# A change to a kernel

A Trainium2 kernel in Tile for eight cores. Each change is traced through the code before it is run; then its result is given, and at the end why.

## The inputs

From the reference program:

~~~python
D_MODEL = 1024
BATCH = 1
SEQ = 512
DEPTH = 2
HEAD_DIM = 64
N_SB_HEADS = 12
SB_WIDTH = N_SB_HEADS * HEAD_DIM
N_MEM_HEADS = 4
MEM_WIDTH = N_MEM_HEADS * HEAD_DIM
MEM_TOKENS = 256
MIX_WIDTH = SB_WIDTH + MEM_WIDTH
POOL_WINDOWS = (2, 4, 8, 16)
N_POOL_GROUPS = len(POOL_WINDOWS)
POOL_WIDTH = SB_WIDTH
POOL_GROUP = POOL_WIDTH // N_POOL_GROUPS
D_FF = -(-8 * D_MODEL // (3 * 256)) * 256
SB_BLOCK = 128
N_A_LAYERS = DEPTH // 2
N_B_LAYERS = DEPTH - N_A_LAYERS
EPS = 1e-6
kernel_name = "yoco_pool_stickbreak_hybrid"
_drawn_inputs = setup_float32
def setup_float32(seed: int = 0) -> dict:
    key = jax.random.key(0)
    ks = jax.random.split(key, 24)
    f32 = jnp.float32
    out_gain = (2.0 * DEPTH) ** -0.5
    def w(k, shape, fan_in, gain=1.0):
        return jax.random.normal(k, shape, f32) * (gain * fan_in ** -0.5)
    def g(k, shape):
        return 1.0 + 0.05 * jax.random.normal(k, shape, f32)
    na, nb = N_A_LAYERS, N_B_LAYERS
    return {
        "x": jax.random.normal(ks[0], (BATCH, SEQ, D_MODEL), f32),
        "mem": jax.random.normal(ks[1], (BATCH, MEM_TOKENS, D_MODEL), f32),
        "mem_norm": g(ks[2], (D_MODEL,)),
        "a_norm_mix": g(ks[3], (na, D_MODEL)),
        "a_w_in": w(ks[4], (na, D_MODEL, MIX_WIDTH), D_MODEL),
        "a_w_group": w(ks[5], (na, N_POOL_GROUPS, POOL_GROUP, POOL_GROUP), POOL_GROUP),
        "a_scale": g(ks[6], (na, POOL_WIDTH)),
        "a_w_mem_kv": w(ks[7], (na, D_MODEL, 2 * MEM_WIDTH), D_MODEL),
        "a_w_out": w(ks[8], (na, MIX_WIDTH, D_MODEL), MIX_WIDTH, out_gain),
        "a_norm_ffn": g(ks[9], (na, D_MODEL)),
        "a_w_gu": w(ks[10], (na, D_MODEL, 2 * D_FF), D_MODEL),
        "a_w_down": w(ks[11], (na, D_FF, D_MODEL), D_FF, out_gain),
        "kv_norm": g(ks[12], (D_MODEL,)),
        "w_kv": w(ks[13], (D_MODEL, 2 * SB_WIDTH), D_MODEL),
        "b_norm_mix": g(ks[14], (nb, D_MODEL)),
        "b_w_q": w(ks[15], (nb, D_MODEL, MIX_WIDTH), D_MODEL),
        "b_w_mem_kv": w(ks[16], (nb, D_MODEL, 2 * MEM_WIDTH), D_MODEL),
        "b_w_out": w(ks[17], (nb, MIX_WIDTH, D_MODEL), MIX_WIDTH, out_gain),
        "b_norm_ffn": g(ks[18], (nb, D_MODEL)),
        "b_w_gu": w(ks[19], (nb, D_MODEL, 2 * D_FF), D_MODEL),
        "b_w_down": w(ks[20], (nb, D_FF, D_MODEL), D_FF, out_gain),
        "final_norm": g(ks[21], (D_MODEL,)),
    }
def setup_float32(seed=0):
    import zlib
    import numpy as np
    out = dict(_drawn_inputs(seed))
    spreads = {}
    factors = {'mem_norm': 8.0,
     'a_norm_mix': 3.14,
     'a_scale': 2.838,
     'a_norm_ffn': 2.81,
     'kv_norm': 4.167,
     'b_norm_mix': 8.0,
     'b_norm_ffn': 3.206}
    for name, (base, spread) in spreads.items():
        noise = np.random.default_rng([zlib.crc32(name.encode()), seed]).standard_normal(out[name].shape)
        drawn = base * np.exp(spread * noise) if base else spread * noise
        out[name] = __import__('jax').numpy.asarray(drawn.astype(out[name].dtype))
    for name, factor in factors.items():
        out[name] = (out[name] * factor).astype(out[name].dtype)
    return out
def setup_inputs():
    return {k: jnp.asarray(v).astype(jnp.bfloat16) for k, v in setup_float32(0).items()}
~~~

## The kernel

This version passes the check below. Parts that the changes do not touch are left out, as marked.

~~~python
import numpy as np
import ml_dtypes
from concourse import mybir
import concourse.bass as bass
BF = mybir.dt.bfloat16
F32 = mybir.dt.float32
HF = mybir.dt.float16
ALU = mybir.AluOpType
ACT = mybir.ActivationFunctionType
AXL = mybir.AxisListType
ALL = [list(range(8))]
AX = ("core_a", "core_b", "hbm")
# ... lines 13 to 15 left out
def input_shard_spec():
    return {"a_w_down": (None, AX, None), "b_w_down": (None, AX, None)}
def _tables():
    bf = ml_dtypes.bfloat16
    common = np.zeros((128, 512), np.float32)
    i = np.arange(128)
    common[:, 0:128] = np.eye(128)
    common[:, 128:256] = -(i[:, None] > i[None, :]).astype(np.float32)
    common[:, 256:384] = -1.0
    common[:, 384:512] = 1.0
    band = np.zeros((8, 128, 400), np.float32)
    mask = np.zeros((8, 128, 16), np.float32)
    for c in range(8):
        g, half = c // 2, c % 2
        w = 2 ** (g + 1)
        t = np.arange(256)
        pos = t + 256 * half
        cnt = np.minimum(pos + 1, w)
        full = np.zeros((272, 256), np.float32)
        for tt in range(256):
            for d in range(w):
                src = tt - d
                if pos[tt] - d >= 0:
                    full[src + 16, tt] += 1.0 / cnt[tt]
            full[tt + 16, tt] -= 1.0
        band[c, :, 0:256] = full[16:144]
        band[c, :, 256:384] = full[144:272, 128:256]
        band[c, 0:16, 384:400] = full[0:16, 0:16]
        q = 16 * c + np.arange(16)
        mask[c] = np.where(i[:, None] < q[None, :], 0.0, NEG)
    return common.astype(bf), band.astype(bf), mask.astype(bf)
def kernel(tc, ins, outs):
    nc = tc.nc
    common_np, band_np, mask_np = _tables()
    common_d = nc.inline_tensor(common_np, name="tbl_common")
    band_d = nc.inline_tensor(band_np, name="tbl_band")
    mask_d = nc.inline_tensor(mask_np, name="tbl_mask")
    V, S, PE, G = nc.vector, nc.scalar, nc.tensor, nc.gpsimd
    def after(dma, inst):
        if inst is not None:
            tc.add_manual_dep(
                dma.ins,
                inst.ins.name,
                mybir.DependencyInfo(mybir.DependencyClass.Sync, mybir.DependencyReason.DATA),
                reason="hold a load back",
            )
    with (
        tc.sbuf_pool(name="wts", bufs=1) as wp,
        tc.sbuf_pool(name="act", bufs=1) as ap,
        tc.sbuf_pool(name="tmp", bufs=2) as tp,
        tc.psum_pool(name="pb", bufs=6) as pb,
        tc.psum_pool(name="psm", bufs=2) as psm,
    ):
        S.preload_act_table_set("natural_log_exp_and_others")
        pid = nc.sync.partition_id()
        grp = pid // 2
        half = pid % 2
        ld = nc.sync.dma_start
        com = wp.tile([128, 512], BF, name="com")
        ident, tri = com[:, 0:128], com[:, 128:256]
        nones, ones = com[:, 256:384], com[:, 384:512]
        vt = wp.tile([64, 128], BF, name="vt")
        V.memset(vt[:], 0.0)
        vecs = ["a_norm_ffn", "kv_norm", "b_norm_mix", "b_norm_ffn", "final_norm"]
        fgb = wp.tile([128, 16], BF, name="fgb")
        x = ins["x"][0]
        front = wp.tile([128, 8192], BF, name="front", tag="wq")
        xt = [front[:, 1024 * t : 1024 * t + 1024] for t in range(2)]
        mt = [front[:, 2048 + 1024 * t : 3072 + 1024 * t] for t in range(2)]
        wkvm = front[:, 4096:6144].rearrange("p (k a n) -> p k a n", k=8, a=4)
        halo = front[0:16, 6144:7168]
        xe = front[0:64, 7168:8192]
        front2 = wp.tile([128, 8192], BF, name="front2", tag="wo")
        win = front2[:, 0:2560].rearrange("p (k n) -> p k n", k=8)
        woa = front2[:, 2560:4608].rearrange("p (t n) -> p t n", t=2)
        wg = wp.tile([96, 2, 192], BF, name="wg")
        band = wp.tile([128, 400], BF, name="band")
        mask = wp.tile([128, 16], BF, name="mask")
        gu = {}
        wd = {}
# ... lines 96 to 128 stand in the diff
            src = ins[f"{nm}_w_gu"][0].rearrange("(k p) (t n) -> p k t n", p=128, t=2)
            for k in range(8):
                after(ld(out=gu[nm][:, k], in_=src[:, k, :, bass.ds(pid * 352, 352)]), dep if k < 4 else dep2)
            ds = ins[f"{nm}_w_down"][0]
# ... lines 133 to 138 stand in the diff
        V.memset(eps[:], EPS)
        fg = wp.tile([128, 16], F32, name="fg")
        V.tensor_copy(fg[:], fgb[:])
        bc = lambda a, shape: a.unsqueeze(len(a.shape)).to_broadcast(shape)
        stat = ap.tile([128, 5], F32, name="stat")
        rst = ap.tile([128, 5], F32, name="rst")
        xT = ap.tile([128, 8, 256], HF, name="xT", tag="drecv0")
        mT = ap.tile([128, 8, 256], HF, name="mT", tag="drecv1")
        hT = ap.tile([128, 8, 16], HF, name="hT")
        def rms_rows(src, rows, col):
            junk = tp.tile([128, 1024], BF, name="junk", bufs=1)
            S.activation(junk[0:rows], src, ACT.Square, accum_out=stat[0:rows, col : col + 1])
            S.activation(rst[0:rows, col : col + 1], stat[0:rows, col : col + 1], ACT.Ln, bias=eps[0:rows], scale=1.0 / 1024)
            S.activation(rst[0:rows, col : col + 1], rst[0:rows, col : col + 1], ACT.Exp, scale=-0.5)
        def flip(src, rows):
            ps = pb.tile([128, 8, rows], BF, name="big")
            sv = src.rearrange("p (j k) -> p k j", k=8)
            for k in range(8):
# ... lines 157 to 167 stand in the diff
            ps = pb.tile([rows, 256], F32, name="big")
            for k in range(8):
                PE.matmul(ps[:], src[:, k, :], win[:, k, 0:256], start=k == 0, stop=k == 7)
            ut = ap.tile([rows, 256], HF, name=f"u{t}")
# ... lines 172 to 199 stand in the diff
        pview = lambda a: a.rearrange("p (b s i) -> p s b i", b=2, s=8)
        def softmax_rows(ps, scale):
            mx = tp.tile([128, 1], F32, name="mx")
            nb = tp.tile([128, 1], F32, name="nb")
            sm = tp.tile([128, 1], F32, name="smx")
            rs = tp.tile([128, 1], F32, name="rsx")
            e = tp.tile([128, 256], F32, name="esm")
            pn = tp.tile([128, 256], HF, name="pn")
            V.tensor_reduce(mx[:], ps, axis=AXL.X, op=ALU.max)
            V.tensor_scalar(nb[:], mx[:], -scale, None, op0=ALU.mult)
            S.activation(e[:], ps, ACT.Exp, bias=nb[:], scale=scale, accum_out=sm[:])
            V.reciprocal(rs[:], sm[:])
# ... lines 212 to 218 stand in the diff
            for j in range(2):
                PE.transpose(pt[:, j, :], pn[:, 128 * j : 128 * j + 128], id16[:])
# ... lines 221 to 227 stand in the diff
        gains = wp.tile([128, 64], F32, name="gains")
        V.tensor_copy(gains[:], vps[:])
        gain = {n: gains[:, 8 * j : 8 * j + 8] for j, n in enumerate(vecs)}
        pT = ap.tile([96, 2, 256], HF, name="pooledT")
        for c in range(2):
            sl = slice(64 + 96 * c, 160 + 96 * c)
            ps = pb.tile([96, 256], F32, name="big")
            PE.matmul(ps[:], u[0][:, sl], band[:, 0:256], start=True, stop=False)
            PE.matmul(ps[:, 128:256], u[1][:, sl], band[:, 256:384], start=False, stop=False)
            PE.matmul(ps[:, 0:16], u[2][:, sl], band[0:16, 384:400], start=False, stop=True)
            V.tensor_copy(pT[:, c, :], ps[:])
        for t, (d0, dn) in enumerate(((0, 128), (128, 64))):
            ps = pb.tile([dn, 256], F32, name="big")
            for c in range(2):
                PE.matmul(ps[:], wg[:, c, d0 : d0 + dn], pT[:, c, :], start=c == 0, stop=c == 1)
            V.tensor_scalar(sview(slab[0:dn, t]), pview(ps[:]), gains[0:dn, 40 + t : 41 + t], None, op0=ALU.mult)
        xsend = ap.tile([128, 8, 8, 32], HF, name="xsend", tag="dsend0")
        pss = [pb.tile([128, 2, 256], F32, name="big") for _ in range(4)]
        for t in range(2):
            for m in range(8):
                PE.matmul(
                    pss[m // 2][:, m % 2, :], woa[:, t, 128 * m : 128 * m + 128], slab[:, t, :],
                    start=t == 0 and m % 2 == 0, stop=t == 1, skip_group_check=True,
                )
        for m in range(0, 8, 2):
            o = xsend[:, :, m : m + 2, :].rearrange("p s m t -> p m s t")
            i = pss[m // 2].rearrange("p m (s t) -> p m s t", s=8)
            if m % 4 == 0:
                S.activation(o, i, ACT.Copy)
            else:
                V.tensor_copy(o, i)
        xrecv = ap.tile([128, 8, 256], HF, name="xrecv")
        with tc.collective(replica_groups=ALL, shared_outs=[xrecv[:]], sems=1, stream="M") as cc:
            inc = cc.remote_dma_broadcast_einops(
# ... lines 262 to 293 stand in the diff
                inc = cc.remote_dma_broadcast_einops(
                    dst[:], h.rearrange("p k t -> p (k t)"), remote_sem=cc.sems[0], repeat="R p f -> S p R f"
# ... lines 296 to 305 stand in the diff
                    for k in range(8):
# ... lines 307 to 313 stand in the diff
                S.activation(e[0:sz], e[0:sz], ACT.Ln, bias=1.0)
                S.activation(e[0:sz], e[0:sz], ACT.Exp, scale=-1.0)
# ... lines 316 to 321 stand in the diff
                for mm_ in range(2):
                    for j, sz in enumerate(FT):
                        PE.matmul(
                            ps[:, mm_, :], wd[nm][0:sz, j, 128 * (m + mm_) : 128 * (m + mm_) + 128], actT[0:sz, j, :], start=j == 0, stop=j == 2
                        )
                o = dsend[:, :, m : m + 2, :].rearrange("p s m t -> p m s t")
                i = ps.rearrange("p m (s t) -> p m s t", s=8)
                if m % 4 == 0:
                    S.activation(o, i, ACT.Copy)
                else:
                    V.tensor_copy(o, i)
            drecv = ap.tile([128, 8, 256], HF, name=f"drecv{nm}{s}", tag=f"drecv{s}")
            with tc.collective(replica_groups=ALL, shared_outs=[drecv[:]], sems=1, stream=s) as cc:
                inc = cc.remote_dma_broadcast_einops(
# ... lines 336 to 380 stand in the diff
            V.memset(t_[:], 0.0)
            qbd.append(t_)
# ... lines 383 to 412 stand in the diff
            with tc.collective(replica_groups=ALL, shared_outs=[kall[s][:]], sems=1, stream=s) as cc:
                inc = cc.remote_dma_broadcast_einops(
                    kall[s][:], ks.rearrange("p i b m -> p (i b m)"), remote_sem=cc.sems[0], repeat="R p f -> S p R f"
                )
# ... lines 417 to 423 stand in the diff
            for m in range(6):
                PE.transpose(ps[:, 128 * m : 128 * m + 128], vT[:, m, :], id16[:])
            vs = ap.tile([32, 768], HF, name=f"vs{s}")
            V.tensor_copy(vs[:], ps[:])
            for b in range(2):
                vall[2 * s + b] = ap.tile([128, 768], HF, name=f"vall{2 * s + b}")
            with tc.collective(replica_groups=ALL, shared_outs=[vall[2 * s][:], vall[2 * s + 1][:]], sems=1, stream=s) as cc:
                inc = 0
                for b in range(2):
                    inc += cc.remote_dma_broadcast_einops(
                        vall[2 * s + b][:], vs[16 * b : 16 * b + 16, :], remote_sem=cc.sems[0], repeat="R p f -> S (R p) f"
                    )
# ... lines 436 to 449 stand in the diff
                    ps[64 * pr : 64 * pr + 64, :], qmb[s][:, pr].rearrange("p a b -> p (a b)"), kTB[:, pr, :], start=True, stop=True
                )
            pn = softmax_rows(ps[:], 0.125)
            pt = psm.tile([128, 2, 128], HF, name="sm")
            for j in range(2):
                PE.transpose(pt[:, j, :], pn[:, 128 * j : 128 * j + 128], id16[:])
            pmT = tp.tile([128, 2, 128], HF, name=f"pmT{s}")
            V.tensor_copy(pmT[:], pt[:])
            ps = psm.tile([128, 2, 64], F32, name="sm")
            for pr in range(2):
                for j in range(2):
                    PE.matmul(
                        ps[:, pr, :], vB[:, j, 2 * pr : 2 * pr + 2, :].rearrange("p a b -> p (a b)"), pmT[:, j, 64 * pr : 64 * pr + 64],
                        start=j == 0, stop=j == 1,
                    )
# ... lines 465 to 470 stand in the diff
                b0 = 1 if kb == nkb - 1 else 0
                nb = 2 - b0
# ... lines 473 to 484 stand in the diff
                    )
                zs.append(z)
                sp = tp.tile([128, 6, nb, 32], F32, name=f"sp{kb}", bufs=1)
                V.tensor_scalar(sp[:], z[:], 40.0, None, op0=ALU.min)
                S.activation(sp[:], sp[:], ACT.Exp)
                S.activation(sp[:], sp[:], ACT.Ln, bias=1.0)
                V.tensor_tensor(sp[:], sp[:], z[:], op=ALU.max)
                spb = tp.tile([128, 6, nb, 32], BF, name=f"spb{kb}", bufs=1)
                V.tensor_copy(spb[:], sp[:])
                sps.append(sp)
                spbs.append(spb)
            for kb in range(nkb):
                z = zs[kb]
                f2 = lambda a: a.rearrange("p a b c -> p (a b c)")
                PE.matmul(f2(z[:]), tri, f2(spbs[kb][:]), start=False, stop=True, skip_group_check=True)
                for k2 in range(kb + 1, nkb):
                    if k2 == nkb - 1:
                        PE.matmul(z[:, :, 1, :], nones, spbs[k2][:, :, 0, :], start=False, stop=True, skip_group_check=True)
                    else:
                        PE.matmul(f2(z[:]), nones, f2(spbs[k2][:]), start=False, stop=True, skip_group_check=True)
                V.tensor_tensor(sps[kb][:], z[:], sps[kb][:], op=ALU.subtract)
                w = tp.tile(list(z.shape), BF, name=f"w{kb}", bufs=1)
                S.activation(w[:], sps[kb][:], ACT.Exp)
                ws.append(w)
            ops = psm.tile([128, 6, 2, 32], F32, name="sm")
# ... lines 510 to 554 stand in the diff
~~~

## The check

Each version is built for the chip and then run in the instruction-level simulator with its race detector on. The run must end, and the outputs must be finite and agree with the reference within bounds. A version can fail by a data race, a semaphore race, a deadlock, NaN or inf, wrong values, a read of memory that it has not written, or a refusal by the build. The simulator fills memory that was never written with NaN and refuses most reads of bytes that still belong to an earlier tile. Tile gives a tile its slot at its first write; tiles of one tag take their slots in the order in which the code first writes them, while other ready work may be reordered; a deadlock over slots is found when the kernel is built.

## Change 1, to the kernel above

~~~diff
--- before.py
+++ after.py
@@ -96,33 +96,34 @@
         pk = lambda w: w.rearrange("(p k) n -> p k n", k=8)
         kp = lambda w: w.rearrange("(k p) n -> p k n", p=128)
         row = lambda nm: ins[nm] if len(ins[nm].shape) == 1 else ins[nm][0]
-        ld(out=xt[0], in_=x[bass.ds(half * 256, 128), :])
-        nc.scalar.dma_start(out=com[:], in_=common_d[:, :])
-        for n, nm in enumerate(("a_norm_mix", "mem_norm")):
-            nc.scalar.dma_start(out=fgb[:, 8 * n : 8 * n + 8], in_=row(nm).rearrange("(p k) -> p k", k=8))
-        ld(out=xt[1], in_=x[bass.ds(half * 256 + 128, 128), :])
-        ld(out=halo, in_=x[bass.ds(half * 240, 16), :])
-        ld(out=win[:, :, 64:320], in_=pk(ins["a_w_in"][0])[:, :, bass.ds(grp * 192, 256)])
-        ld(out=win[:, :, 0:64], in_=pk(ins["a_w_in"][0])[:, :, bass.ds(grp * 64 + 768, 64)])
-        for t in range(2):
-            nc.scalar.dma_start(out=mt[t], in_=ins["mem"][0, 128 * t : 128 * t + 128, :])
-        for nm, o in (("a", 0), ("b", 2)):
+        ld2 = nc.scalar.dma_start
+        for t in range(2):
+            ld(out=mt[t], in_=ins["mem"][0, 128 * t : 128 * t + 128, :])
+        ld2(out=com[:], in_=common_d[:, :])
+        for n, nm in enumerate(("mem_norm", "a_norm_mix")):
+            ld2(out=fgb[:, 8 * n : 8 * n + 8], in_=row(nm).rearrange("(p k) -> p k", k=8))
+        def load_mem_w(nm, o):
             src = pk(ins[f"{nm}_w_mem_kv"][0])
             for j in range(2):
                 ld(out=wkvm[:, :, o + j, :], in_=src[:, :, bass.ds(grp * 64 + 256 * j, 64)])
+        load_mem_w("a", 0)
+        for t in range(2):
+            ld(out=xt[t], in_=x[bass.ds(half * 256 + 128 * t, 128), :])
+        ld(out=halo, in_=x[bass.ds(half * 240, 16), :])
+        ld(out=win[:, :, 0:64], in_=pk(ins["a_w_in"][0])[:, :, bass.ds(grp * 64 + 768, 64)])
+        ld(out=win[:, :, 64:320], in_=pk(ins["a_w_in"][0])[:, :, bass.ds(grp * 192, 256)])
         ld(out=band[:], in_=band_d[bass.ds(pid, 1), :, :].rearrange("o p n -> (o p) n"))
         ld(out=wg[:], in_=ins["a_w_group"][0, bass.ds(grp, 1), :, :].rearrange("o (t p) n -> p (o t) n", p=96))
         ld(out=vt[40:41, :], in_=ins["a_scale"][:, bass.ds(grp * 192, 128)])
         ld(out=vt[41:42, 0:64], in_=ins["a_scale"][:, bass.ds(grp * 192 + 128, 64)])
+        for n, nm in enumerate(vecs):
+            ld(out=vt[8 * n : 8 * n + 8, :], in_=row(nm).rearrange("(k p) -> k p", p=128))
         wo_src = ins["a_w_out"][0]
         ld(out=woa[:, 0, :], in_=wo_src[bass.ds(grp * 192, 128), :])
         ld(out=woa[0:64, 1, :], in_=wo_src[bass.ds(grp * 192 + 128, 64), :])
         ld(out=woa[64:128, 1, :], in_=wo_src[bass.ds(grp * 64 + 768, 64), :])
         for kb in range(4):
             ld(out=xe[16 * kb : 16 * kb + 16, :], in_=x[bass.ds(pid * 16 + 128 * kb, 16), :])
-        for n, nm in enumerate(vecs):
-            ld(out=vt[8 * n : 8 * n + 8, :], in_=row(nm).rearrange("(k p) -> k p", p=128))
-        ld(out=mask[:], in_=mask_d[bass.ds(pid, 1), :, :].rearrange("o p n -> (o p) n"))
         def load_ffn(nm, dep=None, dep2=None):
             gu[nm] = wp.tile([128, 8, 2, 352], BF, name=f"gu{nm}")
             wd[nm] = wp.tile([128, 3, 1024], BF, name=f"wd{nm}")
@@ -133,6 +134,8 @@
             after(ld(out=wd[nm][:, 0:2, :], in_=ds[0:256, :].rearrange("(j p) n -> p j n", p=128)), dep2)
             after(ld(out=wd[nm][0:96, 2, :], in_=ds[256:352, :]), dep2)
         load_ffn("a")
+        load_mem_w("b", 2)
+        ld(out=mask[:], in_=mask_d[bass.ds(pid, 1), :, :].rearrange("o p n -> (o p) n"))
         id16 = wp.tile([128, 128], HF, name="id16")
         G.tensor_copy(id16[:], ident)
         eps = wp.tile([128, 1], F32, name="eps")
@@ -157,11 +160,31 @@
                 PE.transpose(ps[:, k, :], sv[:, k, :], ident[0:rows, 0:rows])
             return ps
         for t in range(2):
+            ps = flip(mt[t], 128)
+            V.tensor_tensor(mT[:, :, 128 * t : 128 * t + 128], ps[:], bc(fg[:, 0:8], [128, 8, 128]), op=ALU.mult)
+            rms_rows(mt[t], 128, 2 + t)
+        def mem_kv(dst, o, pool, nm):
+            for t in range(2):
+                ps = pool.tile([128, 128], F32, name=nm)
+                for k in range(8):
+                    PE.matmul(
+                        ps[:], mT[:, k, 128 * t : 128 * t + 128], wkvm[:, k, o : o + 2].rearrange("p a b -> p (a b)"),
+                        start=k == 0, stop=k == 7,
+                    )
+                S.activation(dst[:, t, :], ps[:], ACT.Copy, scale=rst[:, 2 + t : 3 + t])
+        kvs = ap.tile([128, 2, 128], HF, name="kvs")
+        mem_kv(kvs, 0, psm, "sm")
+        kTa = ap.tile([64, 256], HF, name="kTa")
+        ps = psm.tile([64, 256], HF, name="sm")
+        for t in range(2):
+            PE.transpose(ps[:, 128 * t : 128 * t + 128], kvs[:, t, 0:64], id16[:])
+        V.tensor_copy(kTa[:], ps[:])
+        for t in range(2):
             ps = flip(xt[t], 128)
-            V.tensor_tensor(xT[:, :, 128 * t : 128 * t + 128], ps[:], bc(fg[:, 0:8], [128, 8, 128]), op=ALU.mult)
+            V.tensor_tensor(xT[:, :, 128 * t : 128 * t + 128], ps[:], bc(fg[:, 8:16], [128, 8, 128]), op=ALU.mult)
             rms_rows(xt[t], 128, t)
         ps = flip(halo, 16)
-        V.tensor_tensor(hT[:], ps[:], bc(fg[:, 0:8], [128, 8, 16]), op=ALU.mult)
+        V.tensor_tensor(hT[:], ps[:], bc(fg[:, 8:16], [128, 8, 16]), op=ALU.mult)
         rms_rows(halo, 16, 4)
         u = []
         for t, (src, rows) in enumerate(((xT[:, :, 0:128], 128), (xT[:, :, 128:256], 128), (hT[:], 16))):
@@ -172,28 +195,11 @@
             col = t if t < 2 else 4
             S.activation(ut[:], ps[:], ACT.Copy, scale=rst[0:rows, col : col + 1])
             u.append(ut)
-        for t in range(2):
-            ps = flip(mt[t], 128)
-            V.tensor_tensor(mT[:, :, 128 * t : 128 * t + 128], ps[:], bc(fg[:, 8:16], [128, 8, 128]), op=ALU.mult)
-            rms_rows(mt[t], 128, 2 + t)
         qT = ap.tile([64, 256], HF, name="qT")
-        ps = psm.tile([64, 256], HF, name="sm")
-        for t in range(2):
-            PE.transpose(ps[:, 128 * t : 128 * t + 128], u[t][:, 0:64], id16[:])
-        V.tensor_copy(qT[:], ps[:])
-        kvs = ap.tile([128, 2, 2, 64], HF, name="kvs")
-        mkvb = ap.tile([128, 2, 128], HF, name="mkvb")
-        for t in range(2):
-            ps = psm.tile([128, 256], F32, name="sm")
-            for k in range(8):
-                PE.matmul(ps[:], mT[:, k, 128 * t : 128 * t + 128], wkvm[:, k].rearrange("p a b -> p (a b)"), start=k == 0, stop=k == 7)
-            S.activation(kvs[:, t].rearrange("p a b -> p (a b)"), ps[:, 0:128], ACT.Copy, scale=rst[:, 2 + t : 3 + t])
-            S.activation(mkvb[:, t, :], ps[:, 128:256], ACT.Copy, scale=rst[:, 2 + t : 3 + t])
-        kTa = ap.tile([64, 256], HF, name="kTa")
-        ps = psm.tile([64, 256], HF, name="sm")
-        for t in range(2):
-            PE.transpose(ps[:, 128 * t : 128 * t + 128], kvs[:, t, 0, :], id16[:])
-        V.tensor_copy(kTa[:], ps[:])
+        for t in range(2):
+            ps = psm.tile([64, 128], HF, name="sm")
+            PE.transpose(ps[:], u[t][:, 0:64], id16[:])
+            V.tensor_copy(qT[:, 128 * t : 128 * t + 128], ps[:])
         slab = ap.tile([128, 2, 256], HF, name="slab")
         prT = ap.tile([128, 2, 256], HF, name="prT")
         sview = lambda a: a.rearrange("p (s b i) -> p s b i", b=2, s=8)
@@ -212,7 +218,7 @@
             V.tensor_scalar(pn[:], e[:], rs[:], None, op0=ALU.mult)
             return pn
         for t in range(2):
-            ps = psm.tile([128, 256], F32, name="sm")
+            ps = pb.tile([128, 256], F32, name="big")
             PE.matmul(ps[:], qT[:, 128 * t : 128 * t + 128], kTa[:], start=True, stop=True)
             pn = softmax_rows(ps[:], 0.125)
             pt = psm.tile([128, 2, 128], HF, name="sm")
@@ -221,7 +227,7 @@
             V.tensor_copy(prT[:, :, 128 * t : 128 * t + 128], pt[:])
         ps = psm.tile([128, 256], F32, name="sm")
         for j in range(2):
-            PE.matmul(ps[64:128, :], kvs[:, j, 1, :], prT[:, j, :], start=j == 0, stop=j == 1)
+            PE.matmul(ps[64:128, :], kvs[:, j, 64:128], prT[:, j, :], start=j == 0, stop=j == 1)
         V.tensor_copy(sview(slab[64:128, 1]), pview(ps[64:128, :]))
         vps = psm.tile([128, 64], BF, name="sm")
         PE.transpose(vps[:], vt[:], ident[0:64, 0:64])
@@ -262,32 +268,40 @@
                 xrecv[:], xsend.rearrange("p s m t -> p s (m t)"), remote_sem=cc.sems[0], rearrange="R p S f -> S p R f"
             )
             cc.wait_inc(cc.sems[0], inc, acquire=[xrecv[:]])
-        mkv_all = ap.tile([128, 8, 256], HF, name="mkv_all")
-        with tc.collective(replica_groups=ALL, shared_outs=[mkv_all[:]], sems=1, stream="M") as cc:
-            inc = cc.remote_dma_broadcast_einops(
-                mkv_all[:], mkvb.rearrange("p a b -> p (a b)"), remote_sem=cc.sems[0], repeat="R p f -> S p R f"
-            )
-            cc.wait_inc(cc.sems[0], inc, acquire=[mkv_all[:]])
-        def norm(s, xT_, gs, tag, dt=HF):
+        def split(xn, nm):
+            hi = ap.tile([128, 256], BF, name=f"hi{nm}", tag=f"hi{nm[-1]}")
+            lo = ap.tile([128, 256], HF, name=f"lo{nm}", tag=f"lo{nm[-1]}")
+            xf = xn.rearrange("p a b -> p (a b)")
+            V.tensor_copy(hi[:], xf)
+            V.tensor_tensor(lo[:], xf, hi[:], op=ALU.subtract)
+            return hi, lo
+        def norm(s, ps_x, gs, nm, dt=HF, keep=True):
             sq = tp.tile([128, 8, 32], BF, name="sq")
-            S.activation(sq[:], xT_[:], ACT.Square)
+            S.activation(sq[:], ps_x[:], ACT.Square)
             ps = psm.tile([128, 32], F32, name="sm")
             for k in range(8):
                 PE.matmul(ps[:], ones, sq[:, k, :], start=k == 0, stop=k == 7)
             r = tp.tile([128, 32], F32, name=f"r{s}")
             S.activation(r[:], ps[:], ACT.Ln, bias=eps[:], scale=1.0 / 1024)
             S.activation(r[:], r[:], ACT.Exp, scale=-0.5)
-            res = []
+            xgs = []
             for j, g in enumerate(gs):
                 xg = tp.tile([128, 8, 32], F32, name=f"xg{j}")
-                V.tensor_tensor(xg[:], xT_[:], bc(gain[g], [128, 8, 32]), op=ALU.mult)
-                h = tp.tile([128, 8, 32], dt, name=f"h{s}{j}{tag}", tag=f"h{s}{j}")
+                V.tensor_tensor(xg[:], ps_x[:], bc(gain[g], [128, 8, 32]), op=ALU.mult)
+                xgs.append(xg)
+            if keep:
+                xn = tp.tile([128, 8, 32], F32, name="xn")
+                V.tensor_copy(xn[:], ps_x[:])
+            res = []
+            for j, xg in enumerate(xgs):
+                h = tp.tile([128, 8, 32], dt, name=f"h{s}{j}{nm}", tag=f"h{s}{j}")
                 V.tensor_tensor(h[:], xg[:], r.unsqueeze(1).to_broadcast([128, 8, 32]), op=ALU.mult)
                 res.append(h)
-            return res
-        def proj(ps_out, w, kslice, rhs_of_k, nk=8):
-            for k in range(nk):
-                PE.matmul(ps_out, w[:, k, kslice], rhs_of_k(k), start=k == 0, stop=k == nk - 1)
+            return res, split(xn, f"{nm}{s}") if keep else None
+        def proj(ps_out, w, kslice, rhs_of_k, first):
+            for k in range(8):
+                mm = PE.matmul(ps_out, w[:, k, kslice], rhs_of_k(k), start=first and k == 0, stop=k == 7, skip_group_check=True)
+            return mm
         def gather_h(s, h, nm):
             dst = ap.tile([128, 8, 256], HF, name=f"hall{nm}{s}", tag=f"hall{s}")
             with tc.collective(replica_groups=ALL, shared_outs=[dst[:]], sems=1, stream=s) as cc:
@@ -296,10 +310,9 @@
                 )
                 cc.wait_inc(cc.sems[0], inc, acquire=[dst[:]])
             return dst
-        def ffn(s, nm, hall):
+        def ffn_up(s, nm, hall, marks):
             actT = ap.tile([128, 3, 256], HF, name=f"actT{nm}{s}", tag=f"actT{s}")
             hv = hall.rearrange("p r (k t) -> p r k t", k=8)
-            marks = []
             for j, sz in enumerate(FT):
                 ps = pb.tile([128, 2, 256], F32, name="big")
                 for t in range(2):
@@ -307,7 +320,7 @@
                         mm = PE.matmul(
                             ps[0:sz, t, :], gu[nm][:, k, t, 128 * j : 128 * j + sz], hv[:, :, k, :], start=k == 0, stop=k == 7
                         )
-                marks.append(mm)
+                marks[f"gu{nm}{s}{j}"] = mm
                 e = tp.tile([128, 256], F32, name="e")
                 V.tensor_scalar(e[0:sz], ps[0:sz, 0, :], -40.0, None, op0=ALU.max)
                 S.activation(e[0:sz], e[0:sz], ACT.Exp, scale=-1.0)
@@ -316,6 +329,8 @@
                 e1 = tp.tile([128, 256], F32, name="e1")
                 V.tensor_tensor(e1[0:sz], e[0:sz], ps[0:sz, 0, :], op=ALU.mult)
                 V.tensor_tensor(actT[0:sz, j, :], e1[0:sz], ps[0:sz, 1, :], op=ALU.mult)
+            return actT
+        def ffn_down(s, nm, actT):
             dsend = ap.tile([128, 8, 8, 32], HF, name=f"dsend{nm}{s}", tag=f"dsend{s}")
             for m in range(0, 8, 2):
                 ps = pb.tile([128, 2, 256], F32, name="big")
@@ -336,45 +351,33 @@
                     drecv[:], dsend.rearrange("p s m t -> p s (m t)"), remote_sem=cc.sems[0], rearrange="R p S f -> S p R f"
                 )
                 cc.wait_inc(cc.sems[0], inc, acquire=[drecv[:]])
-            return drecv, marks
-        def fold(s, drecv, xprev, nm):
+            return drecv
+        def flat(t):
+            return t.rearrange("p a b -> p (a b)")
+        def fold(s, parts, res):
             ps = psm.tile([128, 8, 32], F32, name="sm")
-            for r in range(8):
-                PE.matmul(ps.rearrange("p a b -> p (a b)"), ident, drecv[:, r, :], start=r == 0, stop=r == 7)
-            xn = ap.tile([128, 8, 32], F32, name=f"x{nm}{s}")
-            V.tensor_tensor(xn[:], ps[:], xprev, op=ALU.add)
-            return xn
-        x1, hallA = [], []
-        for s in range(2):
+            terms = [res[0][:], res[1][:]] + parts
+            for n, t in enumerate(terms):
+                mm = PE.matmul(flat(ps), id16[:] if t.dtype == HF else ident, t, start=n == 0, stop=n == len(terms) - 1)
+            return ps, mm
+        marks, xres, hall, drecv = {}, {}, {}, {}
+        def stage_a(s):
             ps = psm.tile([128, 8, 32], F32, name="sm")
             for n in range(4):
-                PE.matmul(
-                    ps.rearrange("p a b -> p (a b)"), ident, xrecv[:, 2 * n + s, :], start=n == 0, stop=False, skip_group_check=True
-                )
+                PE.matmul(flat(ps), id16[:], xrecv[:, 2 * n + s, :], start=n == 0, stop=False, skip_group_check=True)
             own = slice(32 * s, 32 * s + 32)
             for k in range(8):
-                PE.matmul(
+                mm = PE.matmul(
                     ps[:, k, :], xe[own, 128 * k : 128 * k + 128], ident[own, own], start=False, stop=k == 7, skip_group_check=True
                 )
-            xn = ap.tile([128, 8, 32], F32, name=f"x1{s}")
-            V.tensor_copy(xn[:], ps[:])
-            x1.append(xn)
-            (h,) = norm(s, xn, ["a_norm_ffn"], "A")
-            hallA.append(gather_h(s, h, "A"))
-        kTB = ap.tile([128, 2, 256], HF, name="kTB")
-        mv = mkv_all.rearrange("p (g h) (t c) -> p g h t c", h=2, t=2)
-        for pr in range(2):
-            for t in range(2):
-                kk = tp.tile([128, 2, 64], HF, name="kk")
-                V.tensor_copy(kk[:], mv[:, 2 * pr : 2 * pr + 2, 0, t, 0:64])
-                ps = psm.tile([128, 128], HF, name="sm")
-                PE.transpose(ps[:], kk.rearrange("p a b -> p (a b)"), id16[:])
-                V.tensor_copy(kTB[:, pr, 128 * t : 128 * t + 128], ps[:])
-        vB = ap.tile([128, 2, 4, 64], HF, name="vB")
-        for t in range(2):
-            V.tensor_copy(vB[:, t], mv[:, :, 0, t, 64:128])
-        mexp = ap.tile([128, 6, 2, 16], BF, name="mexp")
-        V.tensor_copy(mexp.rearrange("p a b c -> p (a b) c"), mask.unsqueeze(1).to_broadcast([128, 12, 16]))
+            marks[f"x1{s}"] = mm
+            (h,), xres[s] = norm(s, ps, ["a_norm_ffn"], "A")
+            hall[s] = gather_h(s, h, "A")
+        stage_a(0)
+        stage_a(1)
+        wkv = wp.tile([128, 8, 1536], BF, name="wkv")
+        wq = wp.tile([128, 8, 1024], BF, name="wq", tag="wq")
+        wob = wp.tile([128, 8, 1024], BF, name="wob", tag="wo")
         qbd, qmb = [], []
         for s in range(2):
             t_ = ap.tile([128, 6, 2, 2, 16], HF, name=f"qbd{s}")
@@ -383,30 +386,16 @@
             t_ = ap.tile([128, 2, 2, 32], HF, name=f"qmb{s}")
             V.memset(t_[:], 0.0)
             qmb.append(t_)
-        kall, vall = {}, {}
-        wkv = wp.tile([128, 8, 1536], BF, name="wkv")
-        wq = wp.tile([128, 8, 1024], BF, name="wq", tag="wq")
-        wob = wp.tile([128, 8, 1024], BF, name="wob", tag="wo")
-        dA, marks = [], []
-        for s in range(2):
-            d, mk = ffn(s, "a", hallA[s])
-            dA.append(d)
-            marks += mk
-        for k in range(0, 8, 2):
-            after(ld(out=wkv[:, k : k + 2, :], in_=kp(ins["w_kv"])[:, k : k + 2, :]), marks[0])
-        for k in range(0, 8, 4):
-            after(ld(out=wq[:, k : k + 4, :], in_=kp(ins["b_w_q"][0])[:, k : k + 4, :]), marks[1])
-        for k in range(0, 8, 4):
-            after(ld(out=wob[:, k : k + 4, :], in_=kp(ins["b_w_out"][0])[:, k : k + 4, :]), marks[3])
-        load_ffn("b", marks[4], marks[4])
-        hallB, x2, x3, dB = [], [], [], []
-        for s in range(2):
-            xn = fold(s, dA[s], x1[s][:], "2")
-            x2.append(xn)
-            hk, hq = norm(s, xn, ["kv_norm", "b_norm_mix"], "B")
+        def stage_b(s):
+            actT = ffn_up(s, "a", hall[s], marks)
+            drecv[s] = ffn_down(s, "a", actT)
+        kall, vall, oBs = {}, {}, {}
+        def stage_c(s):
+            ps, marks[f"x2{s}"] = fold(s, [drecv[s][:, r, :] for r in range(8)], xres[s])
+            (hk, hq), xres[s] = norm(s, ps, ["kv_norm", "b_norm_mix"], "B")
             ps = psm.tile([128, 6, 32], F32, name="sm")
             for m in range(6):
-                proj(ps[:, m, :], wkv, slice(128 * m, 128 * m + 128), lambda k: hk[:, k, :])
+                proj(ps[:, m, :], wkv, slice(128 * m, 128 * m + 128), lambda k: hk[:, k, :], True)
             ks = ap.tile([128, 16, 2, 6], HF, name=f"ks{s}")
             S.activation(ks.rearrange("p i b m -> p m b i"), ps.rearrange("p m (b i) -> p m b i", b=2), ACT.Copy)
             kall[s] = ap.tile([128, 8, 192], HF, name=f"kall{s}")
@@ -417,7 +406,7 @@
                 cc.wait_inc(cc.sems[0], inc, acquire=[kall[s][:]])
             ps = psm.tile([128, 6, 32], F32, name="sm")
             for m in range(6):
-                proj(ps[:, m, :], wkv, slice(768 + 128 * m, 896 + 128 * m), lambda k: hk[:, k, :])
+                proj(ps[:, m, :], wkv, slice(768 + 128 * m, 896 + 128 * m), lambda k: hk[:, k, :], True)
             vT = tp.tile([128, 6, 32], HF, name=f"vT{s}")
             S.activation(vT[:], ps[:], ACT.Copy)
             ps = psm.tile([32, 768], HF, name="sm")
@@ -436,14 +425,15 @@
                 cc.wait_inc(cc.sems[0], inc, acquire=[vall[2 * s][:], vall[2 * s + 1][:]])
             ps = psm.tile([128, 8, 32], F32, name="sm")
             for m in range(8):
-                proj(ps[:, m, :], wq, slice(128 * m, 128 * m + 128), lambda k: hq[:, k, :])
+                mm = proj(ps[:, m, :], wq, slice(128 * m, 128 * m + 128), lambda k: hq[:, k, :], True)
+            marks[f"q{s}"] = mm
             for h in range(2):
                 pp = slice(64 * h, 64 * h + 64)
                 V.tensor_scalar(
                     qbd[s][pp, :, :, h, :], ps[pp, 0:6, :].rearrange("p m (b i) -> p m b i", b=2), 0.125, None, op0=ALU.mult
                 )
                 V.tensor_copy(qmb[s][pp, :, h, :], ps[pp, 6:8, :])
-            oB = ap.tile([128, 8, 32], HF, name=f"oB{s}")
+            oBs[s] = oB = ap.tile([128, 8, 32], HF, name=f"oB{s}")
             ps = psm.tile([128, 256], F32, name="sm")
             for pr in range(2):
                 PE.matmul(
@@ -465,6 +455,8 @@
             for h in range(2):
                 pp = slice(64 * h, 64 * h + 64)
                 V.tensor_copy(oB[pp, 6:8, :], ps[pp, :, 32 * h : 32 * h + 32])
+        def stage_d(s):
+            oB = oBs[s]
             nkb = 2 * s + 2
             zs, sps, spbs, ws = [], [], [], []
             for kb in range(nkb):
@@ -473,12 +465,13 @@
                 z = pb.tile([128, 6, nb, 32], F32, name="big")
                 kv4 = kall[kb // 2].rearrange("p r (i b m) -> p (r i) b m", m=6, b=2)
                 for pr in range(6):
-                    PE.matmul(
+                    mm = PE.matmul(
                         z[:, pr].rearrange("p a b -> p (a b)"),
                         kv4[:, :, kb % 2, pr],
                         qbd[s][:, pr, b0:2].rearrange("p a b c -> p (a b c)"),
                         start=pr == 0, stop=True, skip_group_check=True,
                     )
+                marks[f"z{s}{kb}"] = mm
                 if kb >= 2 * s:
                     PE.matmul(
                         z[:, :, 0, :], ident, mexp.rearrange("p a b c -> p a (b c)"), start=False, stop=True, skip_group_check=True
@@ -510,45 +503,86 @@
             for pr in range(6):
                 for kb in range(nkb):
                     b0 = 1 if kb == nkb - 1 else 0
-                    PE.matmul(
+                    mm = PE.matmul(
                         ops[:, pr, b0:2, :].rearrange("p a b -> p (a b)"),
                         vall[kb][:, 128 * pr : 128 * pr + 128],
                         ws[kb][:, pr].rearrange("p a b -> p (a b)"),
                         start=kb == 0, stop=kb == nkb - 1, skip_group_check=True,
                     )
+            marks[f"pv{s}"] = mm
             for h in range(2):
                 pp = slice(64 * h, 64 * h + 64)
                 V.tensor_copy(
                     oB[pp, 0:6, :].rearrange("p m (b i) -> p m b i", b=2), ops[pp, :, :, 16 * h : 16 * h + 16]
                 )
+        def stage_e(s):
             ps = psm.tile([128, 8, 32], F32, name="sm")
+            for n, t in enumerate(xres[s]):
+                PE.matmul(flat(ps), id16[:] if t.dtype == HF else ident, t[:], start=n == 0, stop=False, skip_group_check=True)
             for m in range(8):
-                proj(ps[:, m, :], wob, slice(128 * m, 128 * m + 128), lambda k: oB[:, k, :])
-            xn = ap.tile([128, 8, 32], F32, name=f"x3{s}")
-            V.tensor_tensor(xn[:], ps[:], x2[s][:], op=ALU.add)
-            x3.append(xn)
-            (h,) = norm(s, xn, ["b_norm_ffn"], "C")
-            hallB.append(gather_h(s, h, "B"))
-        for s in range(2):
-            d, _ = ffn(s, "b", hallB[s])
-            dB.append(d)
-        for s in range(2):
-            xn = fold(s, dB[s], x3[s][:], "4")
-            (y,) = norm(s, xn, ["final_norm"], "D", BF)
+                proj(ps[:, m, :], wob, slice(128 * m, 128 * m + 128), lambda k: oBs[s][:, k, :], False)
+            (h,), xres[s] = norm(s, ps, ["b_norm_ffn"], "C")
+            hall[s] = gather_h(s, h, "B")
+        def stage_f(s):
+            actT = ffn_up(s, "b", hall[s], marks)
+            drecv[s] = ffn_down(s, "b", actT)
+        def stage_g(s):
+            ps, _ = fold(s, [drecv[s][:, r, :] for r in range(8)], xres[s])
+            (y,), _ = norm(s, ps, ["final_norm"], "D", BF, False)
             ps = psm.tile([32, 1024], BF, name="sm")
             for k in range(8):
                 PE.transpose(ps[:, 128 * k : 128 * k + 128], y[:, k, :], ident)
             yo = ap.tile([32, 1024], BF, name=f"yo{s}")
             V.tensor_copy(yo[:], ps[:])
-            ya2 = ap.tile([128, 2, 1024], BF, name=f"ya{s}", tag=f"hall{s}")
-            ya = [ya2[:, b, :] for b in range(2)]
-            with tc.collective(replica_groups=ALL, shared_outs=[ya2[:]], sems=1, stream=s) as cc:
+            ya = ap.tile([128, 2, 1024], BF, name=f"ya{s}", tag=f"hall{s}")
+            with tc.collective(replica_groups=ALL, shared_outs=[ya[:]], sems=1, stream=s) as cc:
                 inc = 0
                 for b in range(2):
                     inc += cc.remote_dma_broadcast_einops(
-                        ya[b], yo[16 * b : 16 * b + 16, :], remote_sem=cc.sems[0], repeat="R p f -> S (R p) f"
-                    )
-                cc.wait_inc(cc.sems[0], inc, acquire=[ya2[:]])
+                        ya[:, b, :], yo[16 * b : 16 * b + 16, :], remote_sem=cc.sems[0], repeat="R p f -> S (R p) f"
+                    )
+                cc.wait_inc(cc.sems[0], inc, acquire=[ya[:]])
             for b in range(2):
                 kb = 2 * s + b
-                ld(out=outs[0][0, 128 * kb : 128 * kb + 128, :], in_=ya[b])
+                ld(out=outs[0][0, 128 * kb : 128 * kb + 128, :], in_=ya[:, b, :])
+        stage_b(0)
+        mkvb = ap.tile([128, 2, 128], HF, name="mkvb")
+        mem_kv(mkvb, 2, psm, "sm")
+        mkv_all = ap.tile([128, 8, 256], HF, name="mkv_all")
+        with tc.collective(replica_groups=ALL, shared_outs=[mkv_all[:]], sems=1, stream="M") as cc:
+            inc = cc.remote_dma_broadcast_einops(
+                mkv_all[:], mkvb.rearrange("p a b -> p (a b)"), remote_sem=cc.sems[0], repeat="R p f -> S p R f"
+            )
+            cc.wait_inc(cc.sems[0], inc, acquire=[mkv_all[:]])
+        kTB = ap.tile([128, 2, 256], HF, name="kTB")
+        mv = mkv_all.rearrange("p (g h) (t c) -> p g h t c", h=2, t=2)
+        for pr in range(2):
+            for t in range(2):
+                kk = tp.tile([128, 2, 64], HF, name="kk")
+                V.tensor_copy(kk[:], mv[:, 2 * pr : 2 * pr + 2, 0, t, 0:64])
+                ps = psm.tile([128, 128], HF, name="sm")
+                PE.transpose(ps[:], kk.rearrange("p a b -> p (a b)"), id16[:])
+                V.tensor_copy(kTB[:, pr, 128 * t : 128 * t + 128], ps[:])
+        vB = ap.tile([128, 2, 4, 64], HF, name="vB")
+        for t in range(2):
+            V.tensor_copy(vB[:, t], mv[:, :, 0, t, 64:128])
+        mexp = ap.tile([128, 6, 2, 16], BF, name="mexp")
+        V.tensor_copy(mexp.rearrange("p a b c -> p (a b) c"), mask.unsqueeze(1).to_broadcast([128, 12, 16]))
+        for k in range(0, 8, 2):
+            after(ld(out=wkv[:, k : k + 2, :], in_=kp(ins["w_kv"])[:, k : k + 2, :]), marks["gua00"])
+        stage_c(0)
+        stage_b(1)
+        for k in range(0, 8, 4):
+            after(ld(out=wq[:, k : k + 4, :], in_=kp(ins["b_w_q"][0])[:, k : k + 4, :]), marks["gua11" if k == 0 else "x20"])
+        stage_c(1)
+        stage_d(0)
+        for k in range(0, 8, 2):
+            after(ld(out=wob[:, k : k + 2, :], in_=kp(ins["b_w_out"][0])[:, k : k + 2, :]), marks["z00" if k < 4 else "z01"])
+        stage_e(0)
+        stage_d(1)
+        load_ffn("b", marks["pv0"], marks["z13"])
+        stage_e(1)
+        stage_f(0)
+        stage_f(1)
+        stage_g(0)
+        stage_g(1)
~~~

### Trace

1. The hunks, in order.
 - Loads: `mem` rows first on the sync queue; `fgb` halves swapped; `load_mem_w` fills `wkvm` columns 0:2 early, 2:4 after `load_ffn("a")`; `vecs` rows and `mask` moved.
 - Memory block: `flip(mt)`, `mT`, `mem_kv`, `kvs` (now [128,2,128]), `kTa` come before `xT`; pool `psm`, tag "sm".
 - `xT` and `hT` take `fg[:, 8:16]`; `qT` is made per t.
 - Softmax scores move to `pb`; `kvs[:, j, 64:128]` replaces `kvs[:, j, 1, :]`.
 - `split`, new `norm` reading PSUM, new `proj(first)`; `ffn` becomes `ffn_up` and `ffn_down`; `marks` becomes a dict.
 - `fold` adds the residual through the PE; `stage_a` to `stage_g` replace the loops.
 - `wkv`, `wq` (tag "wq"), `wob` (tag "wo") are declared after `stage_a`.
 - Final block: the stage calls, interleaved with weight loads held back by `marks`.

2. `fgb`: the loop enumerates `("mem_norm", "a_norm_mix")`, so columns 0:8 hold mem_norm and 8:16 a_norm_mix. `mT` multiplies by `fg[:, 0:8]`, `xT` and `hT` by `fg[:, 8:16]`. The swap agrees at all three readers.

3. Does `mem_kv` read `wkvm` columns before they are loaded? The first call has o=0 and reads 0:2, filled by `load_mem_w("a", 0)`. The second has o=2 and follows `load_mem_w("b", 2)`. Each product is 2×64 = 128 columns, matching `ps` [128,128]. `kvs[:, t, 0:64]` is the key half and 64:128 the value half, as before. `rst` columns 2 and 3 are written by `rms_rows(mt[t], 128, 2 + t)` ahead of the call. These are sound.

4. Does `mT` lose its slot? It has tag "drecv1", bufs=1. The next tile of that tag is `drecva1`, written in `stage_b(1)`. The last reader of `mT` is `mem_kv(mkvb, 2, ...)`, written after `stage_b(0)` and before `stage_b(1)`. `xT` (tag "drecv0") is finished before `drecva0`. No cycle.

5. `split` tags: nm is "A0", "A1", "B0", ..., so `hi{nm[-1]}` is hi0 or hi1, one slot each. In `stage_c(0)`, `fold` reads hiA0 and loA0 before `norm` writes hiB0 and loB0. In `stage_e(0)` the residual matmuls read the B pair before the C pair is written. Each old tile's last reader precedes the next tile's first write.

6. Accumulation in `fold` and `stage_e`: `ps` is [128,8,32] F32, 1024 bytes, one bank. In `stage_e` hi starts with `start=n == 0`, clearing the bits; lo and then eight `proj(..., False)` calls add without another start. Could a later start wipe a sum? `proj` has `start=first and k == 0`, which is False there. In `stage_c` `first` is True and each m starts over, but by then the previous m's columns are complete, and the Trainium skill's PSUM page says a start clears bits and not data. Values survive.

7. Dtypes in the PE: hi is BF with `ident` (BF), lo is HF with `id16`, and `xrecv` and `drecv` are HF with `id16`. The choice `id16[:] if t.dtype == HF else ident` matches each.

8. `psm` has two slots. `norm` holds `ps_x` and takes one more for the sum; the readers of both are then written (`xg`, `xn`, `r`) before the next "sm" tile. Two suffice.

9. Now the weight loads against their readers, in the order the code writes them:
 - `stage_b(0)` sets gua00, gua01, gua02.
 - the `wkv` loads wait on gua00.
 - `stage_c(0)`.
 - `stage_b(1)` sets gua10, gua11, gua12.
 - the `wq` loads wait on `marks["gua11" if k == 0 else "x20"]`.
 - `stage_c(1)`, `stage_d(0)`, the `wob` loads, `stage_e(0)`, `stage_d(1)`, `load_ffn("b", ...)`, `stage_e(1)`.

10. `wkv`: written by four loads, k = 0, 2, 4, 6, all before `stage_c(0)`. Its readers follow and gain the data dependency. Good.

11. `wq`: who writes its bytes before the first read? `stage_c` contains `proj(ps[:, m, :], wq, slice(128 * m, 128 * m + 128), lambda k: hq[:, k, :], True)`, in a loop of eight m. First trip, `stage_c(0)`, m=0, k=0: the matmul reads `wq[:, 0, 0:128]`. A middle trip, m=4, k=3, reads `wq[:, 3, 512:640]`; the last reads `wq[:, 7, 896:1024]`. All 64 matmuls are traced within `stage_c(0)`. The only lines writing `wq` are the two `ld(out=wq[:, k : k + 4, :], ...)`, traced after `stage_b(1)`, thus after those reads.

12. Could the scheduler put the loads first? Dependencies are found from the order of accesses. A read with no earlier write of that tile has no producer, and the later load becomes a write after the read, ordered behind it. So the queries of s=0 cannot receive the weights on any schedule. For k=0 the load also waits on gua11, made in `stage_b(1)`.

13. What is in those bytes? The tag "wq" slot, 16 KiB per partition, belonged to `front`: `xt`, `mt`, `wkvm`, `halo`, `xe`. `wq` has no write yet, so it has not taken the slot. The read therefore meets a tile that was never written, or memory still holding `front`'s data. This is met in `stage_c(0)`, and neither the hold-back marks nor the tag supply a producer.

14. Remaining loads. `wob` is loaded before `stage_e(0)`, its first reader, on z00 and z01, both set in `stage_d(0)` (nkb=2). `load_ffn("b", marks["pv0"], marks["z13"])` follows `stage_d(1)`, where nkb=4 gives z13, and precedes `stage_f(0)`. `mkv_all`, `kTB`, `vB` and `mexp` are written before `stage_c(0)`. `ya` is 2×1024×2 = 4096 bytes, equal to the hall tile's 8×256×2. None adds a fault.

15. Weighing: one fault, certain on every schedule. `stage_c(0)` reads `wq` before any load of it is written in the program. The likeliest report is a read of an unwritten tile. A deadlock, with the read lacking a slot that only the later load would give, or a build refusal, is a lesser possibility, since the Trainium skill does not say how such a read is reported. The forecast is a failing read of unwritten memory.

Verdict before the run: it reads memory that it has not written, or goes out of bounds (chance of passing: 3 in 100).

### Result

The version read memory that it had not written, or went out of bounds.

~~~text
concourse.bass_interp.WorkerFailure: Worker process crashed during simulation: 1 (exit code 1), 3 (exit code 1), 4 (exit code 1), 5 (exit code 1), 6 (exit code 1), 7 (exit code 1), 8 (exit code 1)
Worker 1 raised RuntimeError: Attempt to read data for sbuf tensor wq_492 (id: 70) accessed memory that's potentially conflicting with
- front_116 (line 82, id: 9)
(The other workers' errors are in this exception's `raised`, and on stderr.)
~~~

## Trying a fix

Step 11 found this fault: `stage_c(0)` reads `wq` before its loads. The message's `wq_492` (id 70) is that tile; `front_116` (line 82, id 9) is the earlier holder of tag "wq". The repair must write `wq` first, on marks already set: `gua01` and `gua02`.

~~~diff
--- before.py
+++ after.py
@@ -571,8 +571,8 @@
         for k in range(0, 8, 2):
             after(ld(out=wkv[:, k : k + 2, :], in_=kp(ins["w_kv"])[:, k : k + 2, :]), marks["gua00"])
+        for k in range(0, 8, 4):
+            after(ld(out=wq[:, k : k + 4, :], in_=kp(ins["b_w_q"][0])[:, k : k + 4, :]), marks["gua01" if k == 0 else "gua02"])
         stage_c(0)
         stage_b(1)
-        for k in range(0, 8, 4):
-            after(ld(out=wq[:, k : k + 4, :], in_=kp(ins["b_w_q"][0])[:, k : k + 4, :]), marks["gua11" if k == 0 else "x20"])
         stage_c(1)
         stage_d(0)
~~~

Both halves of `wq` are now written before the 64 query matmuls of `stage_c(0)`. The last readers of `front`, `xe` in `stage_a` and `wkvm` in the second `mem_kv`, are traced earlier, so the slot can pass without a cycle. Both marks come from `stage_b(0)`. No tile is added. The remaining risk is a wrong value or a race in the later stages, which the first fault kept from running. Chance of passing: 85 in 100.

The patched version passed the check.

The run confirms that with both `wq` loads written ahead of `stage_c(0)` the check passes; the patched version was not run on a chip. The patch cures the fault. It gives up the later hold-back on "gua11" and "x20": the marks that the loads now wait for are "gua01" and "gua02". Calling `stage_b(1)` and then the loads before `stage_c(0)` would keep "gua11", but give up the interleaving; no run tested that.

## Why change 1 failed

A read takes its producer from the writes that stand before it in the program, and a hold-back mark only delays a load, so it cannot supply one. The rule comes from the order in which Tile records accesses; a tile also takes its slot only at its first write.

In the kernel before the change both `wq` loads stood ahead of the loop containing the projection.

By the code, the result on a chip would be wrong too (not run): the queries of s=0 would be computed from whatever `front`'s slot holds, mostly activations and memory weights, instead of `b_w_q`.

The trace in hindsight. The forecast was right. Steps 11 and 12 decided it: the first lists the `wq` reads of `stage_c(0)` before the only two loads, the second shows that no schedule can put the loads first.

The result settles the alternative that step 13 left open: the slot still belonged to `front`. It also settles step 15's doubt between a read fault, a build refusal and a deadlock: the build went through and the simulator stopped at the read.

The patched version passed, so no second fault that the check can see was hidden behind the first.

To carry over. When stages are reordered and weight loads are moved between the calls, check for each loaded tile that the loads that fill the bytes of a read are written ahead of that read, above all where the tile reuses an earlier tile's tag.
